# A change to a kernel

A Trainium2 kernel in Tile. Each change is traced through the code before it is run; then its result is given, and at the end why.

## The inputs

From the reference program:

~~~python
D_MODEL = 1024
BATCH = 1
SEQ = 256
DEPTH = 1
ATTN_HEADS = 6
ATTN_HEAD_DIM = 64
ATTN_WIDTH = ATTN_HEADS * ATTN_HEAD_DIM
MOBA_BLOCK = 256
MOBA_TOPK = 3
MOBA_QUERY_CHUNK = 64
SSD_HEADS = 6
SSD_HEAD_DIM = 64
SSD_WIDTH = SSD_HEADS * SSD_HEAD_DIM
SSD_GROUPS = 2
SSD_STATE = 128
SSD_CONV = 4
SSD_CHUNK = 128
XBC_WIDTH = SSD_WIDTH + 2 * SSD_GROUPS * SSD_STATE
POOL_WINDOWS = (2, 4, 8, 16)
POOL_GROUPS = len(POOL_WINDOWS)
POOL_GROUP_DIM = 64
POOL_WIDTH = POOL_GROUPS * POOL_GROUP_DIM
MIX_WIDTH = ATTN_WIDTH + SSD_WIDTH + POOL_WIDTH
IN_PROJ_WIDTH = 3 * ATTN_WIDTH + SSD_WIDTH + XBC_WIDTH + SSD_HEADS + POOL_WIDTH
FFN_HIDDEN = ((8 * D_MODEL // 3 + 255) // 256) * 256
NORM_EPS = 1e-6
NEG_INF = -1e30
CTX_LEN = 256
GRID_W = 64
N_HEADS = 8
HEAD_DIM = 64
D_ATTN = N_HEADS * 2 * HEAD_DIM
D_HYENA = D_MODEL
SHORT_CONV = 3
FILTER_EMB = 33
FILTER_ORDER = 64
DECAY_TARGET = 1e-2
FAST_DECAY_PCT = 0.3
SLOW_DECAY_PCT = 1.5
D_FF = 2816
ROPE_THETA = 10000.0
def setup_inputs(seed=0):
    out = dict(first_inputs(seed))
    for name, value in second_inputs(seed + 1).items():
        if name != "x":
            out[name + "_2"] = value
    return out
def setup_inputs(seed=0):
    import zlib
    import numpy as np
    out = dict(_drawn_inputs(seed))
    spreads = {}
    factors = {'conv_b': 3.688,
     'b_ada_2': 3.528,
     'norm_g_2': 4.758,
     'hy_conv_b_2': 8.0,
     'filt_b1_2': 6.502,
     'filt_b2_2': 5.885,
     'filt_b3_2': 4.794,
     'filt_freq_2': 8.0,
     'lambda_k1_2': 8.0,
     'subln_g_2': 8.0}
    for name, (base, spread) in spreads.items():
        noise = np.random.default_rng([zlib.crc32(name.encode()), seed]).standard_normal(out[name].shape)
        drawn = base * np.exp(spread * noise) if base else spread * noise
        out[name] = jnp.asarray(drawn.astype(out[name].dtype))
    for name, factor in factors.items():
        out[name] = (out[name] * factor).astype(out[name].dtype)
    return out
~~~

## The kernel

This version passes the check below. Parts that the changes do not touch are left out, as marked.

~~~python
import math
from contextlib import ExitStack
import numpy as np
import concourse.bass as bass
import concourse.tile as tile
import concourse.bacc as bacc
from concourse import mybir
from concourse.bass_utils import run_bass_kernel_spmd
F32 = mybir.dt.float32
F32R = mybir.dt.float32r
I32 = mybir.dt.int32
AF = mybir.ActivationFunctionType
OP = mybir.AluOpType
AX = mybir.AxisListType
T = 256
DM = 1024
HID1 = 2816
HID2 = 2816
EPS = 1e-6
NEG = -1e30
LAM_INIT = 0.8 - 0.6 * math.exp(-0.3 * 0)
CHUNK = 256
WIN_BLOCKS = ([("xbc", i) for i in range(7)] + [("z", i) for i in range(3)] + [("p", i) for i in range(2)]
              + [("q", i) for i in range(3)] + [("k", i) for i in range(3)])
WIN_START = {"q": 0, "k": 384, "v": 768, "z": 1152, "xbc": 1536, "dt": 2432, "p": 2438}
def groups_of(npairs, per):
    out = []
    i = 0
    while i < npairs:
        n = min(per, npairs - i)
        out.append((i, n))
        i += n
    return out
class Cols:
    def __init__(self):
        self.n = 0
        self.at = {}
    def add(self, name, n):
        self.at[name] = (self.n, n)
        self.n += n
PARAMS = Cols()
for _name, _n in (("norm_ffn", 8), ("norm_g", 48), ("b_ada", 72),
                  ("conv_w", 28), ("conv_b", 7), ("ssd_norm", 3), ("pool_scale", 2), ("d_skip", 3),
                  ("hy_w", 72), ("hy_b", 24), ("hy_bias", 8), ("fb1", 1), ("fb2", 1), ("fb3", 1),
                  ("ffreq", 1), ("dt_bias", 6), ("a_log", 6), ("subln", 128)):
    PARAMS.add(_name, _n)
def cols(v):
    v = np.asarray(v, dtype=np.float32).reshape(-1, 128)
    return v.T
def rows(v):
    v = np.asarray(v).reshape(1, -1)
    return np.broadcast_to(v, (128, v.shape[1]))
def pad128(v):
    out = np.zeros((128, 1), np.float32)
    out[:v.shape[0], 0] = v
    return out
def kblocks(w):
    k, n = w.shape
    return w.reshape(k // 128, 128, n).transpose(1, 0, 2)
def chunked(w, width=CHUNK):
    k, n = w.shape
    return np.ascontiguousarray(
        w.reshape(k // 128, 128, n // width, width).transpose(2, 1, 0, 3))
def wide(w):
    k, n = w.shape
    return np.ascontiguousarray(
        w.reshape(2, k // 256, 128, n // 512, 512).transpose(3, 0, 2, 1, 4))
def down_groups(w, groups):
    return np.concatenate([wide(w[p0 * 256:(p0 + n) * 256]).reshape(-1) for p0, n in groups])
CAT_ORDER = (4, 5, 6, 7, 3, 0, 1, 2)
# ... lines 71 to 130 left out
def prep(i):
# ... lines 132 to 137 left out
    p = {
        "norm_ffn": cols(g["norm_ffn"]),
        "norm_g": cols(g["norm_g_2"]), "b_ada": cols(g["b_ada_2"]),
        "conv_w": cols(g["conv_w"]), "conv_b": cols(g["conv_b"]), "ssd_norm": cols(g["ssd_norm"]),
        "pool_scale": cols(g["pool_scale"]), "d_skip": cols(np.repeat(g["d_skip"].reshape(-1), 64)),
        "hy_w": cols(g["hy_conv_w_2"]), "hy_b": cols(g["hy_conv_b_2"]), "hy_bias": cols(g["hy_bias_2"]),
        "fb1": pad128(g["filt_b1_2"][0]), "fb2": pad128(g["filt_b2_2"][0]), "fb3": pad128(np.tile(g["filt_b3_2"][0], 2)),
        "ffreq": pad128(np.tile(g["filt_freq_2"][0], 2)), "dt_bias": rows(g["dt_bias"]), "a_log": rows(g["a_log"]),
# ... lines 146 to 155 left out
    a["w_v1"] = np.ascontiguousarray(kblocks(np.concatenate([w_in[:, 1024:1152], w_in[:, 2432:2438]], axis=1)))
    pw = np.zeros((128, 2, 128), np.float32)
    for q in range(4):
        o = 64 * (q % 2)
        pw[o:o + 64, q // 2, o:o + 64] = g["pool_w"][0, q]
    a["pool_w"] = pw
    a["w_out"] = wide(g["w_out"][0].reshape(8, 128, DM)[list(CAT_ORDER)].reshape(DM, DM))
    a["w_gu"] = chunked(g["w_gate_up"][0])
# ... lines 164 to 178 left out
def body(ctx, tc, A, out, dbg=None):
    nc = tc.nc
    V, S, P, PE = nc.vector, nc.scalar, nc.gpsimd, nc.tensor
    dbg = dbg or {}
    cst = ctx.enter_context(tc.tile_pool(name="cst", bufs=1))
    wp = ctx.enter_context(tc.tile_pool(name="wp", bufs=1))
    big = ctx.enter_context(tc.tile_pool(name="big", bufs=1))
    tmp = ctx.enter_context(tc.tile_pool(name="tmp", bufs=1))
    psp = ctx.enter_context(tc.tile_pool(name="psp", bufs=1, space=bass.MemoryType.PSUM))
    NB8 = 13
    def view(t, shape):
        n = 1
        for d_ in shape[1:]:
            n *= d_
        v = t[0:shape[0], 0:n]
        if len(shape) == 3:
            v = v.rearrange("p (a b) -> p a b", a=shape[1])
        elif len(shape) == 4:
            v = v.rearrange("p (a b c) -> p a b c", a=shape[1], b=shape[2])
        elif len(shape) == 5:
            v = v.rearrange("p (a b c d) -> p a b c d", a=shape[1], b=shape[2], c=shape[3])
        return v
    def new(pool, cap, shape, dt, name, tag, bufs):
        return view(pool.tile([128, cap], dt, name=name, tag=tag, bufs=bufs), shape)
    def s8(name, shape, dt=F32):
        return new(big, 2048, shape, dt, name, "s8", NB8)
    def t2(name, shape, dt=F32):
        return new(tmp, 512, shape, dt, name, "t2", 6)
    def t1(name, shape, dt=F32):
        return new(tmp, 256, shape, dt, name, "t1", 6)
    def stat_acc(name):
        return new(tmp, 256, [128, T], F32, name, "stat", 1)
    def tiny(name, shape):
        return new(tmp, 16, shape, F32, name, "tiny", 16)
    def mm_ps(name, shape):
        return new(psp, 512, shape, F32, name, "mm", 4)
    def sm_ps(name, shape):
        return new(psp, 512, shape, F32, name, "sm", 4)
    def show(name, ap):
        if name in dbg:
            nc.sync.dma_start(dbg[name], ap)
    def f(ap):
        return ap.bitcast(F32)
    x = s8("x", [128, 2, DM])
    ident = cst.tile([128, 128], F32, name="ident")
    prm = cst.tile([128, PARAMS.n], F32, name="prm")
    gmix = cst.tile([128, 8], F32, name="gmix")
    for tb in range(2):
        for c in range(2):
            nc.sync.dma_start(x[:, tb, c * 512:c * 512 + 512], A["x"][tb, :, c * 512:c * 512 + 512])
        if tb == 0:
            nc.sync.dma_start(ident, A["ident"])
            nc.sync.dma_start(gmix, A["gmix"])
    def pc(name, j=0, n=1):
        o, _ = PARAMS.at[name]
        return prm[:, o + j:o + j + n]
    ones = cst.tile([128, 128], F32, name="ones")
    V.memset(ones, 1.0)
    def split(src, hi, lo, eng=None):
        S.copy(hi, src)
        (eng or V).tensor_tensor(lo, src, f(hi), op=OP.subtract)
    def chunk(src, kb, w, eng=None, parts=2):
        raw = new(wp, 2048, [128, kb, w], F32, "raw", "raw", 3)
# ... lines 242 to 257 left out
        def get(k, c0, c1):
            i, kk = (0, k) if k < h0 else (1, k - h0)
            return his[i][:, kk, c0:c1], los[i][:, kk, c0:c1]
        return get
    def flat(name, off, kb, w=CHUNK):
        src = A[name]
        return bass.AP(tensor=src.tensor, offset=src.offset + off, ap=[[kb * w, 128], [w, kb], [1, w]])
    def mm3(ps, wpair, xpair, first, last):
        wh, wl = wpair
        xh, xl = xpair
        PE.matmul(ps, wh, xh, start=first, stop=False)
        PE.matmul(ps, wh, xl, start=False, stop=False)
        return PE.matmul(ps, wl, xh, start=False, stop=last)
    def fm_block(ps, get, c0, hh, hl, ks):
        for n, k in enumerate(ks):
            mm = mm3(ps, get(k, c0, c0 + 128), (hh(k), hl(k)), n == 0, n == len(ks) - 1)
        return mm
    def fm_pair(items, hh, hl, ks):
        for n, k in enumerate(ks):
            for ps, get, c0 in items:
                mm3(ps, get(k, c0, c0 + 128), (hh(k), hl(k)), n == 0, n == len(ks) - 1)
    def tm_block(ps, get, w, hh, hl, tb, ks):
        t0 = tb * 128
        for n, k in enumerate(ks):
            wh, wl = get(k, 0, w)
            xh, xl = hh(k)[:, t0:t0 + 128], hl(k)[:, t0:t0 + 128]
            PE.matmul(ps, xh, wh, start=n == 0, stop=False)
            PE.matmul(ps, xh, wl, start=False, stop=False)
            PE.matmul(ps, xl, wh, start=False, stop=n == len(ks) - 1)
    def wide_part(ps, get, hh, hl, tb, k0, n, first, last):
        t0 = tb * 128
        for i in range(n):
            wh, wl = get(i, 0, 512)
            xh, xl = hh(k0 + i)[:, t0:t0 + 128], hl(k0 + i)[:, t0:t0 + 128]
            PE.matmul(ps, xh, wh, start=first and i == 0, stop=False)
            PE.matmul(ps, xh, wl, start=False, stop=False)
            PE.matmul(ps, xl, wh, start=False, stop=last and i == n - 1)
    def kb_of(t):
        return lambda k: t[:, k, :]
    def rsqrt(y, m, n):
        mh = tiny("mh", [128, n])
        q = tiny("nq", [128, n])
        V.tensor_scalar(y.bitcast(I32), m.bitcast(I32), -0.5, 1597463007.0, op0=OP.mult, op1=OP.add)
        V.tensor_scalar(mh, m, -0.5, None, op0=OP.mult)
        for _ in range(3):
            V.tensor_tensor(q, y, y, op=OP.mult)
            V.tensor_tensor(q, q, mh, op=OP.mult)
            V.scalar_tensor_tensor(y, q, 1.5, y, op0=OP.add, op1=OP.mult)
    def sumsq(dst, src, eng=None):
        n = src.shape[-1]
        jk = new(tmp, 512, [128, n], F32, "jq", "t2", 6) if n <= 512 else wada("jq", [128, n])
        if eng is V:
            V.scalar_tensor_tensor(jk, src, 1.0, src, op0=OP.mult, op1=OP.mult, accum_out=dst)
        else:
            S.activation(jk, src, AF.Square, accum_out=dst)
    def rstd(parts, scale=None):
        k = parts.shape[1]
        m = tiny("m", [128, k])
# ... lines 316 to 318 left out
        col = [slice(j, j + 1) for j in range(k)]
        if scale is None:
            for j, c in enumerate(col):
                V.tensor_scalar(m[:, c], parts[:, j, 0:1], parts[:, j, 1:2], EPS * DM, op0=OP.add, op1=OP.add)
        else:
            for j, c in enumerate(col):
                V.tensor_scalar(m[:, c], parts[:, j, 0:1], parts[:, j, 1:2], scale[:, c], op0=OP.add, op1=OP.mult)
            for j, c in enumerate(col):
                V.tensor_scalar(m[:, c], m[:, c], scale[:, c], EPS * DM, op0=OP.mult, op1=OP.add)
        V.tensor_scalar(y.bitcast(I32), m.bitcast(I32), -0.5, 1597463007.0 + 5 * 2 ** 23, op0=OP.mult, op1=OP.add)
        V.tensor_scalar(mh, m, -0.5 / DM, None, op0=OP.mult)
# ... lines 330 to 335 left out
    def by_token(src, r, share=()):
        xn = s8("xn", [128, 2, DM])
        for tb in range(2):
            for c in range(2):
                cs = slice(c * 512, c * 512 + 512)
                if tb == 1 and c in share:
                    V.tensor_scalar(xn[:, tb, cs], src[:, tb, cs], r[tb], None, op0=OP.mult)
                else:
                    S.activation(xn[:, tb, cs], src[:, tb, cs], AF.Copy, scale=r[tb])
        return xn
    def halves(r):
        return [r[:, tb:tb + 1] for tb in range(2)]
    def turn(src, p, ps=None, tbs=(0, 1)):
        if ps is None:
            ps = sm_ps("tr", [128, 2, T])
        for i in range(2):
            b = 2 * p + i
            for tb in tbs:
                PE.transpose(ps[:, i, tb * 128:tb * 128 + 128], src[:, tb, b * 128:b * 128 + 128], ident)
        return ps
    def scaled(ps, p, gcol, shift, hi, lo):
        if shift is None:
            for i in range(2):
                S.activation(hi(2 * p + i), ps[:, i], AF.Copy, scale=gcol(2 * p + i))
                V.scalar_tensor_tensor(lo(2 * p + i), ps[:, i], gcol(2 * p + i), f(hi(2 * p + i)),
                                       op0=OP.mult, op1=OP.subtract)
            return
        t = t2("nt", [128, 2, T])
        for i in range(2):
            b = 2 * p + i
            S.activation(t[:, i], ps[:, i], AF.Identity, bias=shift(b), scale=gcol(b))
            V.tensor_copy(hi(b), t[:, i])
            V.tensor_tensor(lo(b), t[:, i], f(hi(b)), op=OP.subtract)
    def to_features(src, gcol, shift, hi, lo, apart=False):
        if apart:
            ps = [turn(src, p, None, (0,)) for p in range(4)]
        for p in range(4):
            scaled(turn(src, p, ps[p], (1,)) if apart else turn(src, p), p, gcol, shift, hi, lo)
    grows = nc.dram_tensor("grows", [4, DM], F32, kind="Internal").ap()
    def row_of(dst, col, i):
        nc.sync.dma_start(bass.AP(tensor=grows.tensor, offset=grows.offset + i * DM, ap=[[1, 128], [128, 8]]), col)
        nc.sync.dma_start(dst, bass.AP(tensor=grows.tensor, offset=grows.offset + i * DM, ap=[[0, 128], [1, DM]]))
    def bcast_tok(r):
        ps = sm_ps("rb", [128, T])
        for j in range(2):
            b = t1("rbc", [128, 128])
            V.tensor_copy(b, r[:, j:j + 1].to_broadcast([128, 128]))
            PE.matmul(ps[:, j * 128:j * 128 + 128], b, ident, start=True, stop=True)
        return ps
    def pair_new(nm):
        return s8(nm + "h", [128, 8, T], F32R), s8(nm + "l", [128, 8, T], F32R)
    def wada(name, shape):
        return new(tmp, DM, shape, F32, name, "wada", 3)
    hh, hl = pair_new("hx")
    K8 = list(range(8))
    HH, HL = kb_of(hh), kb_of(hl)
# ... lines 392 to 403 left out
    mod = cst.tile([128, 72], F32, name="mod")
    modc = cst.tile([128, 40], F32, name="modc")
    def ada(j0, j1):
        for c in range(j0, j1):
            w = wada("wada", [128, DM])
            nc.sync.dma_start(w, A["w_ada"][c])
            if c < 40:
                jk = wada("jk", [128, DM])
                V.scalar_tensor_tensor(jk, w, 1.0, cc[:, 1], op0=OP.mult, op1=OP.mult, accum_out=modc[:, c:c + 1])
            V.scalar_tensor_tensor(w, w, 1.0, cc[:, 0], op0=OP.mult, op1=OP.mult, accum_out=mod[:, c:c + 1])
    kscr = nc.dram_tensor("kscr", [128, 4, DM], F32, kind="Internal").ap()
    fs = cst.tile([128, 8], F32, name="fsum")
    def hyena_filter():
# ... lines 417 to 427 left out
        MAGIC = 12582912.0
        for l in range(3):
            M_ = 128 if l == 2 else 64
            wl_ = fw[0:kk, 2:4].rearrange("p a b -> p (a b)") if l == 2 else fw[0:kk, l]
            ps = sm_ps("fm", [M_, T])
            PE.matmul(ps, wl_, cur[0:kk], start=True, stop=True)
            y = t1("fy", [M_, T])
            V.tensor_scalar(y, ps, pc(("fb1", "fb2", "fb3")[l])[0:M_], pc("ffreq")[0:M_], op0=OP.add, op1=OP.mult)
            n = t1("fn", [M_, T])
            V.tensor_scalar(n, y, 1.0 / (2 * math.pi), MAGIC, op0=OP.mult, op1=OP.add)
            V.tensor_scalar(n, n, MAGIC, None, op0=OP.subtract)
            for cst_ in (C1, C2, C3):
                V.scalar_tensor_tensor(y, n, -cst_, y, op0=OP.mult, op1=OP.add)
# ... lines 441 to 451 left out
        for hf in range(2):
# ... lines 453 to 455 left out
            for tb in range(2):
                dec = t2("dec", [128, 512])
                nc.sync.dma_start(dec, A["decay"][:, tb, cs])
                pf = sm_ps("pf", [128, 512])
                PE.matmul(pf, cur[0:64, tb * 128:tb * 128 + 128], fw4[0:64, cs], start=True, stop=True)
                pb = sm_ps("pb", [128, 512])
                PE.matmul(pb, cur[64:128, tb * 128:tb * 128 + 128], fw4[64:128, cs], start=True, stop=True)
                a = t2("fa", [128, 512])
# ... lines 464 to 467 left out
                V.tensor_tensor(fsd[:, 0, tb], a, dec, op=OP.add)
                V.tensor_tensor(fsd[:, 1, tb], a, dec, op=OP.subtract)
                S.activation(a, a, AF.Abs)
                S.activation(dec, dec, AF.Abs)
                V.tensor_tensor(a, a, dec, op=OP.add)
                fab.append(a)
                yield
            psn = sm_ps("psn", [128, 4])
            for c in range(4):
                for tb in range(2):
# ... lines 478 to 484 left out
        for hf, fsd in enumerate(fsds):
            cs = slice(hf * 512, hf * 512 + 512)
            for i in range(2):
                parts = []
                for par in (i, 1 - i):
                    ps = sm_ps("ks", [128, 512])
                    PE.matmul(ps, tf[:, 2 * par + i], fsd[:, i, par], start=True, stop=True)
                    kt = t2("kt", [128, 512])
# ... lines 493 to 495 left out
                P.tensor_tensor(ks, parts[0], parts[1], op=OP.add)
                P.tensor_tensor(parts[0], parts[0], parts[1], op=OP.subtract)
                for m, k_ in enumerate((ks, parts[0])):
                    nc.sync.dma_start(kscr[:, 2 * i + m, cs], k_)
# ... lines 500 to 511 left out
    def evac_win(ps, items):
        for j, (nm, i) in enumerate(items):
            src = ps[j]
            if nm == "xbc":
                u_ = t1("xu", [128, T])
                V.tensor_tensor(u_, src, rb0, op=OP.mult)
                src = u_
                t = t1("cv", [128, T])
                S.activation(t, src, AF.Identity, bias=pc("conv_b", i), scale=pc("conv_w", 3 * 7 + i))
                for k in range(3):
                    d = 3 - k
                    V.scalar_tensor_tensor(t[:, d:], src[:, :T - d], pc("conv_w", k * 7 + i), t[:, d:],
                                           op0=OP.mult, op1=OP.add)
                S.activation(xc[:, i], t, AF.Silu)
            elif nm == "q":
                V.scalar_tensor_tensor(qk1[:, i], src, 0.125, rb0, op0=OP.mult, op1=OP.mult)
            elif nm == "k":
                V.tensor_tensor(qk1[:, 3 + i], src, rb0, op=OP.mult)
            elif nm == "p":
                V.tensor_tensor(pl[:, i, 16:], src, rb0, op=OP.mult)
            else:
                V.tensor_tensor(z1[:, i], src, rb0, op=OP.mult)
                S.activation(z1[:, i], z1[:, i], AF.Silu)
    win_mm = {}
    def win_chunk(c):
        get = chunk(A["w_in"][c], 8, 256, (None, P if c in (1,2,3,4,5,6,7,8,) else None)) if c else get0
        if c == 0:
            ps = [mm_ps("win", [128, T]) for _ in range(2)]
            fm_pair([(ps[ob], get, ob * 128) for ob in range(2)], HH, HL, K8)
        else:
            ps = mm_ps("win", [128, 2, T])
            ps = [ps[:, ob] for ob in range(2)]
            for ob in range(2):
                mm = fm_block(ps[ob], get, ob * 128, HH, HL, K8)
            win_mm[c] = mm.ins
        evac_win(ps, WIN_BLOCKS[2 * c:2 * c + 2])
    def v_chunk(nm, w):
        getv = chunk(A[nm], 8, w, (None, P))
        ps = mm_ps("p" + nm, [128, 2, w])
        for tb in range(2):
            tm_block(ps[:, tb], getv, w, HH, HL, tb, K8)
        return ps
    def bc6(ap):
        return ap[:, None, :].to_broadcast([128, 2, 6])
    win_chunk(0)
    tri = cst.tile([128, 128], F32, name="tri")
    smask = cst.tile([128, 128], F32, name="smask")
    amask = cst.tile([128, 256], F32, name="amask")
    rope = cst.tile([128, 2, T], F32, name="rope")
    win_chunk(1)
    next(filt)
    win_chunk(2)
    ps = v_chunk("w_v1", 134)
    nc.sync.dma_start(tri, A["tri"])
    nc.sync.dma_start(smask, A["smask"])
    for tb in range(2):
        S.activation(v1[:, tb, 256:384], ps[:, tb, 0:128], AF.Copy, scale=r0[:, tb:tb + 1])
        V.scalar_tensor_tensor(dtr[:, tb], ps[:, tb, 128:134], r0[:, tb:tb + 1], pc("dt_bias", 0, 6),
                               op0=OP.mult, op1=OP.add)
    win_chunk(3)
    win_chunk(4)
    ab = tiny("ab", [128, 2, 6])
    V.scalar_tensor_tensor(ab, dtr, -1.0, dtr, op0=OP.mult, op1=OP.min)
    S.activation(ab, ab, AF.Exp)
    al = tiny("al", [128, 6])
    S.activation(al, pc("a_log", 0, 6), AF.Exp)
    den = tiny("den", [128, 2, 6])
    V.tensor_scalar(den, ab, 2.0, None, op0=OP.add)
    V.reciprocal(den, den)
    V.tensor_tensor(ab, ab, den, op=OP.mult)
    s2_ = tiny("s2", [128, 2, 6])
    V.tensor_tensor(s2_, ab, ab, op=OP.mult)
    pol = tiny("pol", [128, 2, 6])
    V.tensor_scalar(pol, s2_, 2.0 / 17, None, op0=OP.mult)
    for kk in (15, 13, 11, 9, 7, 5, 3):
        V.scalar_tensor_tensor(pol, pol, 2.0 / kk, s2_, op0=OP.add, op1=OP.mult)
    V.scalar_tensor_tensor(pol, pol, 2.0, ab, op0=OP.add, op1=OP.mult)
    dt = tiny("dt", [128, 2, 6])
    V.scalar_tensor_tensor(dt, dtr, 0.0, pol, op0=OP.max, op1=OP.add)
    dta = tiny("dta", [128, 2, 6])
    V.scalar_tensor_tensor(dta, dt, -1.0, bc6(al), op0=OP.mult, op1=OP.mult)
    ps = sm_ps("acu", [128, 2, 6])
    for c in range(2):
        with tc.issue_after(win_mm[4]):
            PE.matmul(ps[:, c], tri, dta[:, c], start=True, stop=True)
    acum = tiny("acum", [128, 2, 6])
    V.tensor_copy(acum, ps)
    ps = sm_ps("tot", [128, 6])
    PE.matmul(ps, ones, dta[:, 0], start=True, stop=True)
    dend = tiny("dend", [128, 6])
    V.tensor_tensor(dend, ps, acum[:, 0], op=OP.subtract)
    S.activation(dend, dend, AF.Exp)
    ssb = s8("ssb", [128, 2048])
    xdt = [ssb[:, 384 * i:384 * i + 384].rearrange("p (a b) -> p a b", a=6) for i in range(2)]
    xdd = ssb[:, 768:1152].rearrange("p (a b) -> p a b", a=6)
    prev = ssb[:, 1152:1536].rearrange("p (a b) -> p a b", a=6)
    GT = ssb[:, 1536:2048].rearrange("p (a b) -> p a b", a=4)
    for c in range(2):
        ps = sm_ps("xT", [128, 6, 64])
        for b in range(3):
            PE.transpose(ps[:, 2 * b:2 * b + 2].rearrange("p a c -> p (a c)"), xc[:, b, c * 128:c * 128 + 128], ident)
        V.tensor_tensor(xdt[c], ps, dt[:, c, :, None].to_broadcast([128, 6, 64]), op=OP.mult)
    V.tensor_tensor(xdd, xdt[0], dend[:, :, None].to_broadcast([128, 6, 64]), op=OP.mult)
    ps = sm_ps("bT", [128, 2, 128])
    for g in range(2):
        PE.transpose(ps[:, g], xc[:, 3 + g, 0:128], ident)
    bT = t1("bT", [128, 2, 128])
    S.copy(bT, ps)
    ps = sm_ps("stt", [128, 6, 64])
    for g in range(2):
        PE.matmul(ps[:, 3 * g:3 * g + 3].rearrange("p a c -> p (a c)"), bT[:, g],
                  xdd[:, 3 * g:3 * g + 3].rearrange("p a c -> p (a c)"), start=True, stop=True)
    S.copy(prev, ps)
    ps = sm_ps("G", [128, 4, 128])
    for g in range(2):
        for c in range(2):
            PE.matmul(ps[:, 2 * g + c], xc[:, 3 + g, c * 128:c * 128 + 128], xc[:, 5 + g, c * 128:c * 128 + 128],
                      start=True, stop=True)
    S.copy(GT, ps)
    def ssd_decay(h):
        g = h // 3
        psa = sm_ps("psa", [128, 2, 128])
        for c in range(2):
            db = t1("db", [128, 128])
            V.tensor_copy(db, dta[:, c, h:h + 1].to_broadcast([128, 128]))
            PE.matmul(psa[:, c], db, tri, start=True, stop=True)
        M = t2("M", [128, 3, 128])
        S.activation(M[:, 2], psa[:, 1], AF.Exp)
        for c in range(2):
            V.scalar_tensor_tensor(M[:, c], psa[:, c], acum[:, c, h:h + 1], smask, op0=OP.subtract, op1=OP.add)
        S.activation(M[:, 0:2], M[:, 0:2], AF.Exp)
        V.tensor_tensor(M[:, 2], M[:, 2], xc[:, 5 + g, 128:256], op=OP.mult)
        V.tensor_tensor(M[:, 0:2], M[:, 0:2], GT[:, 2 * g:2 * g + 2], op=OP.mult)
        return M
    Ms = {0: ssd_decay(0)}
    for b in range(3):
        psy = sm_ps("psy", [128, T])
        for hh_ in range(2):
            h = 2 * b + hh_
            o = 64 * hh_
            if h < 5:
                Ms[h + 1] = ssd_decay(h + 1)
            M = Ms.pop(h)
            PE.matmul(psy[o:o + 64, 0:128], xdt[0][:, h], M[:, 0], start=True, stop=True)
            PE.matmul(psy[o:o + 64, 128:256], xdt[1][:, h], M[:, 1], start=True, stop=False)
            PE.matmul(psy[o:o + 64, 128:256], prev[:, h], M[:, 2], start=False, stop=True)
        V.scalar_tensor_tensor(xc[:, b], xc[:, b], pc("d_skip", b), psy, op0=OP.mult, op1=OP.add)
    next(filt)
    win_chunk(5)
    next(filt)
    csrc = A["cc"]
    nc.sync.dma_start(cc, bass.AP(tensor=csrc.tensor, offset=csrc.offset, ap=[[0, 128], [DM, 2], [1, DM]]))
    S.activation(cc, cc, AF.Silu)
    nc.sync.dma_start(amask, A["amask"])
    nc.sync.dma_start(rope, A["rope"])
    ch, cl = pair_new("cat")
    gsel = cst.tile([128, 3, 2], F32, name="gsel")
    V.memset(gsel, 0.0)
    V.memset(gsel[:, 0, 0:1], 1.0)
    V.memset(gsel[0:64, 1, 0:1], 1.0)
    V.memset(gsel[64:128, 1, 1:2], 1.0)
    V.memset(gsel[:, 2, 1:2], 1.0)
    ys = z1
    sq = wada("ysq", [128, 3, T])
    for b in range(3):
        V.tensor_tensor(ys[:, b], xc[:, b], z1[:, b], op=OP.mult)
        S.activation(sq[:, b], ys[:, b], AF.Square)
    ps = sm_ps("gst", [128, 2, 2])
    for tb in range(2):
        for b in range(3):
            PE.matmul(ps[:, tb], sq[:, b, tb * 128:tb * 128 + 128], gsel[:, b], start=b == 0, stop=b == 2)
    m = tiny("m", [128, 2, 2])
    V.tensor_scalar(m, ps, 1.0 / 192, EPS, op0=OP.mult, op1=OP.add)
    r = tiny("r", [128, 2, 2])
    rsqrt(r.rearrange("p a b -> p (a b)"), m.rearrange("p a b -> p (a b)"), 4)
    rbs = []
    for tb in range(2):
        RB = t2("RB", [128, 2, 192])
        V.tensor_copy(RB, r[:, tb, :, None].to_broadcast([128, 2, 192]))
        rbs.append(RB.rearrange("p a b -> p (a b)"))
    for b in range(3):
        ps = sm_ps("rbg", [128, T])
        for tb in range(2):
            PE.matmul(ps[:, tb * 128:tb * 128 + 128], rbs[tb][:, b * 128:b * 128 + 128], ident, start=True, stop=True)
        t = t1("nt", [128, T])
        V.scalar_tensor_tensor(t, ys[:, b], pc("ssd_norm", b), ps, op0=OP.mult, op1=OP.mult)
        split(t, ch[:, 3 + b], cl[:, 3 + b])
    pinv = t2("pinv", [128, 2, T])
    nc.sync.dma_start(pinv, A["pinv"])
    pw = cst.tile([128, 2, 128], F32, name="pw")
    nc.sync.dma_start(pw, A["pool_w"])
    A0, A1 = plm[:, 1], plm[:, 2]
    D = slice(16, 16 + T)
    def sh(n):
        return slice(16 - n, 16 + T - n)
    P.tensor_tensor(A0[:, :, D], pl[:, :, D], pl[:, :, sh(1)], op=OP.add)
    P.tensor_tensor(A1[64:128, 0, D], A0[64:128, 0, D], A0[64:128, 0, sh(2)], op=OP.add)
    P.tensor_tensor(A1[:, 1, D], A0[:, 1, D], A0[:, 1, sh(2)], op=OP.add)
    P.tensor_copy(A1[0:64, 0, D], A0[0:64, 0, D])
    P.tensor_tensor(A0[:, 1, D], A1[:, 1, D], A1[:, 1, sh(4)], op=OP.add)
    P.tensor_tensor(A1[64:128, 1, D], A0[64:128, 1, D], A0[64:128, 1, sh(8)], op=OP.add)
    P.tensor_copy(A1[0:64, 1, D], A0[0:64, 1, D])
    P.tensor_tensor(A1[:, :, D], A1[:, :, D], pinv, op=OP.mult)
    P.tensor_tensor(A1[:, :, D], A1[:, :, D], pl[:, :, D], op=OP.subtract)
    for b in range(2):
        ps = sm_ps("pp", [128, T])
        PE.matmul(ps, pw[:, b], A1[:, b, D], start=True, stop=True)
        S.activation(ch[:, 6 + b], ps, AF.Copy, scale=pc("pool_scale", b))
        V.scalar_tensor_tensor(cl[:, 6 + b], ps, pc("pool_scale", b), f(ch[:, 6 + b]), op0=OP.mult, op1=OP.subtract)
    for c in (6, 7, 8):
        win_chunk(c)
    ps = v_chunk("w_v0", 256)
    for tb in range(2):
        S.activation(v1[:, tb, 0:256], ps[:, tb], AF.Copy, scale=r0[:, tb:tb + 1])
    def att_soft(h):
        b, o = h // 2, 64 * (h % 2)
        sc = sm_ps("sc", [128, 3, 128])
        PE.matmul(sc[:, 0], qk1[o:o + 64, b, 0:128], qk1[o:o + 64, 3 + b, 0:128], start=True, stop=True)
        PE.matmul(sc[:, 1:3].rearrange("p a c -> p (a c)"), qk1[o:o + 64, b, 128:256], qk1[o:o + 64, 3 + b, :],
                  start=True, stop=True)
        sm = t2("sm", [128, 3, 128])
        nm = tiny("nm", [128, 2])
        ssum = tiny("ssum", [128, 2])
        for i, (c0, c1) in enumerate(((1, 3), (0, 1))):
            w = sm[:, c0:c1].rearrange("p a c -> p (a c)")
            V.tensor_tensor(w, sc[:, c0:c1].rearrange("p a c -> p (a c)"), amask[:, 128 * i:256], op=OP.add)
            V.tensor_reduce(nm[:, i:i + 1], w, axis=AX.X, op=OP.max, negate=True)
            S.activation(w, w, AF.Exp, bias=nm[:, i:i + 1], accum_out=ssum[:, i:i + 1])
        V.reciprocal(ssum, ssum)
        for i, (c0, c1) in enumerate(((1, 3), (0, 1))):
            w = sm[:, c0:c1].rearrange("p a c -> p (a c)")
            if i:
                V.tensor_scalar(w, w, ssum[:, i:i + 1], None, op0=OP.mult)
            else:
                S.mul(w, w, ssum[:, i:i + 1])
        return sm
    Ps = {0: att_soft(0)}
    for b in range(3):
        po = sm_ps("po", [128, T])
        for hh_ in range(2):
            h = 2 * b + hh_
            o = 64 * hh_
            if h < 5:
                Ps[h + 1] = att_soft(h + 1)
            next(filt, None)
            sm = Ps.pop(h)
            pt = sm_ps("pt", [128, 3, 128])
            for i in range(3):
                PE.transpose(pt[:, i], sm[:, i], ident)
            PT = t2("PT", [128, 3, 128])
            S.copy(PT, pt)
            PE.matmul(po[o:o + 64, :], v1[:, 0, h * 64:h * 64 + 64], PT[:, 0:2].rearrange("p a c -> p (a c)"),
                      start=True, stop=False)
            PE.matmul(po[o:o + 64, 128:256], v1[:, 1, h * 64:h * 64 + 64], PT[:, 2], start=False, stop=True)
        split(po, ch[:, b], cl[:, b])
    show("cat_h", f(ch))
    show("cat_l", f(cl))
    CH, CL = (lambda i: ch[:, CAT_ORDER[i]]), (lambda i: cl[:, CAT_ORDER[i]])
    sq1 = tiny("sq1", [128, 2, 2])
    hh, hl = pair_new("hf")
    HFH, HFL = kb_of(hh), kb_of(hl)
    wps = {(c, tb): mm_ps("wo", [128, 512]) for c in range(2) for tb in range(2)}
    for half in range(2):
        for c in range(2):
            get = chunk(A["w_out"][c, half], 4, 512, P)
            for tb in range(2):
                wide_part(wps[c, tb], get, CH, CL, tb, 4 * half, 4, half == 0, half == 1)
                if half:
                    d = x[:, tb, c * 512:c * 512 + 512]
                    V.tensor_tensor(d, d, wps[c, tb], op=OP.add)
                    sumsq(sq1[:, tb, c:c + 1], d)
    show("x1", x)
    xn = by_token(x, halves(rstd(sq1)), (0, 1))
    for _ in range(5):
        next(filt, None)
    to_features(xn, lambda b: pc("norm_ffn", b), None, HFH, HFL)
    for _ in filt:
        pass
    show("fs", fs)
    def up_single(h_, wname, npairs, p, hid, q, eng):
        SH, SL = h_
        ga = chunk(A[wname][p], 8, 256, eng if p == 0 else None)
        ua = chunk(A[wname][npairs + p], 8, 256, eng if p == 0 else None)
        pg = mm_ps("pg", [128, 2, T])
        pu = mm_ps("pu", [128, 2, T])
        if p == 0:
            for ob in range(2):
                fm_pair([(pg[:, ob], ga, ob * 128), (pu[:, ob], ua, ob * 128)], SH, SL, K8)
        else:
            for ps, get in ((pg, ga), (pu, ua)):
                for ob in range(2):
                    fm_block(ps[:, ob], get, ob * 128, SH, SL, K8)
        a = new(tmp, 512, [128, 2, T], F32, "sg", "sg", 2)
        S.activation(a, pg, AF.Silu)
        ins = V.tensor_tensor(a, a, pu, op=OP.mult)
        split(a, hid[q // 2][:, q % 2, 0], hid[q // 2][:, q % 2, 1])
        return ins
    def up_joint(jh, jl, wname, npairs, p, hid, q):
        ga = chunk(A[wname][p], 8, 256)
        ua = chunk(A[wname][npairs + p], 8, 256)
        pg = [mm_ps("pg", [128, 512]) for _ in range(2)]
        pu = [mm_ps("pu", [128, 512]) for _ in range(2)]
        if p == 0:
            for s_ in (1, 0):
                cs = slice(s_ * T, s_ * T + T)
                SH, SL = (lambda k: jh(k)[:, cs]), (lambda k: jl(k)[:, cs])
                for ob in range(2):
                    fm_pair([(pg[ob][:, cs], ga, ob * 128), (pu[ob][:, cs], ua, ob * 128)], SH, SL, K8)
        else:
            for ps, get in ((pg, ga), (pu, ua)):
                for ob in range(2):
                    fm_block(ps[ob], get, ob * 128, jh, jl, K8)
        for ob in range(2):
            a = new(tmp, 512, [128, 512], F32, "sg", "sg", 2)
            S.activation(a, pg[ob], AF.Silu)
            ins = V.tensor_tensor(a, a, pu[ob], op=OP.mult)
            split(a, hid[q][:, 0, ob], hid[q][:, 1, ob])
        return ins
    def piece(wdn, off, n, c, half, eng=None):
        return chunk(flat(wdn, off + (2 * c + half) * n * 128 * 512, n, 512), n, 512, eng)
    def down(wdn, off, kb, streams, first, last, tail=False, eng=None, ahead={}):
        n = kb // 2
        def load(c, half, eng=None):
            return ahead.get((c, half)) or piece(wdn, off, n, c, half, eng)
        if tail:
            (h_, l_), sink = streams[0]
            ps = {(c, tb): mm_ps("pd", [128, 512]) for c in range(2) for tb in range(2)}
            for c in range(2):
                get = load(c, 0)
                for tb in range(2):
                    wide_part(ps[c, tb], get, h_, l_, tb, 0, n, True, False)
            gets = [load(c, 1) for c in range(2)]
            for tb in range(2):
                for c in range(2):
                    wide_part(ps[c, tb], gets[c], h_, l_, tb, n, n, False, True)
                    sink(ps[c, tb], c, tb, first, last)
            return
        for c in range(2):
            ps = {(i, tb): mm_ps("pd", [128, 512]) for i in range(len(streams)) for tb in range(2)}
            for half in range(2):
                get = load(c, half, eng if c == 1 else None)
                for i, ((h_, l_), sink) in enumerate(streams):
                    for tb in range(2):
                        wide_part(ps[i, tb], get, h_, l_, tb, half * n, n, half == 0, half == 1)
                        if half:
                            sink(ps[i, tb], c, tb, first, last)
    def ffn_single(h_, wup, wdn, npairs, groups, sink, each=None, hook=None, tail=False, eng=None):
        off = 0
        for gi, (p0, n) in enumerate(groups):
            hid = [s8("hid", [128, 2, 2, 2, T], F32R) for _ in range((n + 1) // 2)]
            for q in range(n):
                ins = up_single(h_, wup, npairs, p0 + q, hid, q, eng)
                if each:
                    with tc.issue_after(ins.ins):
                        each(p0 + q)
            acc = (lambda k: hid[k // 4][:, (k // 2) % 2, 0, k % 2], lambda k: hid[k // 4][:, (k // 2) % 2, 1, k % 2])
            last = gi == len(groups) - 1
            if last and hook:
                hook()
            down(wdn, off, 2 * n, [(acc, sink)], gi == 0, last, tail and last)
            off += 2 * n * 128 * DM
    ADA1 = (1, 1, 2, 1, 2, 1, 2, 1, 2, 1, 2)
    ADA2 = (5, 6, 6, 6, 6, 6, 6, 6, 6, 3, 0)
    acc_ = [0]
    def ada_next(n):
        j0, j1 = acc_[0], acc_[0] + n
        if n == 0:
            return
        ada(j0, j1)
        acc_[0] = j1
        V.tensor_tensor(mod[:, j0:j1], mod[:, j0:j1], pc("b_ada", j0, n), op=OP.add)
        if j0 < 40:
            j1 = min(j1, 40)
            V.tensor_tensor(modc[:, j0:j1], modc[:, j0:j1], pc("b_ada", j0, j1 - j0), op=OP.add)
    def a_col(nm, m_, sc_, g_):
        t = cst.tile([128, 8], F32, name=nm)
        V.scalar_tensor_tensor(t, m_[:, 8 * sc_:8 * sc_ + 8], 1.0, pc("norm_g", 8 * g_, 8), op0=OP.add, op1=OP.mult)
        return lambda b: t[:, b:b + 1]
    def sh_col(m_, k):
        return lambda b: m_[:, 8 * k + b:8 * k + b + 1]
    def g_col(nm, m_, k, g_, half):
        t = cst.tile([128, 8], F32, name=nm)
        V.scalar_tensor_tensor(t, m_[:, 8 * k:8 * k + 8], 0.5 if half else 1.0, pc("norm_g", 8 * g_, 8),
                               op0=OP.mult, op1=OP.mult)
        return t
    cx = s8("ctx", [128, 2, DM])
    for tb in range(2):
        nc.sync.dma_start(cx[:, tb], A["ctx"][tb])
    joint = []
    def jpart(i, s_):
        return lambda k: joint[2 * i + k // 4][:, k % 4, s_ * T:s_ * T + T]
    def ctx_norm():
        joint.extend(s8("j", [128, 4, 512], F32R) for _ in range(4))
        sq = tiny("sqc", [128, 2, 2])
        for tb in range(2):
            for c in range(2):
                sumsq(sq[:, tb, c:c + 1], cx[:, tb, c * 512:c * 512 + 512])
        to_features(by_token(cx, halves(rstd(sq))), a_col("Ac0", modc, 1, 0), sh_col(modc, 0), jpart(0, 1), jpart(1, 1))
    sq2, sq2g = tiny("sq2", [128, 2, 2]), tiny("sq2g", [128, 2, 2])
    fin = {}
    def sink1(ps, c, tb, first, last):
        cs = slice(c * 512, c * 512 + 512)
        d = x[:, tb, cs]
        V.tensor_tensor(d, d, ps, op=OP.add)
        if last:
            if not fin:
                fin["g"] = s8("gfin", [128, 2048])[:, 0:DM]
                src = A["gfin"]
                nc.sync.dma_start(fin["g"], bass.AP(tensor=src.tensor, offset=src.offset, ap=[[0, 128], [1, DM]]))
                fin["x"] = s8("xg", [128, 2, DM])
            g = fin["x"][:, tb, cs]
            V.tensor_tensor(g, d, fin["g"][:, cs], op=OP.mult)
            sumsq(sq2[:, tb, c:c + 1], d)
            sumsq(sq2g[:, tb, c:c + 1], g)
    ffn_single((HFH, HFL), "w_gu", "w_dn", HID1 // 256, GRP1, sink1,
               each=lambda p: ada_next(ADA1[p]), hook=ctx_norm)
    show("x2", x)
    xg = fin["x"]
    r1 = rstd(sq2)
    r12 = rstd(sq2g, r1)
    V.tensor_tensor(r12, r12, r1, op=OP.mult)
    to_features(by_token(xg, halves(r12), (0, 1)), a_col("Ax0", mod, 1, 0), sh_col(mod, 0), jpart(0, 0), jpart(1, 0))
    for tb in range(2):
        S.activation(x[:, tb], xg[:, tb], AF.Copy, scale=r1[:, tb:tb + 1])
    show("xs", x)
    def post_norm(acc, r, res, tb, to=None, sqn=None, eng=None):
        for c in range(2):
            cs = slice(c * 512, c * 512 + 512)
            d = res[:, tb, cs]
            V.scalar_tensor_tensor(d, acc[:, tb, cs], r, d, op0=OP.mult, op1=OP.add)
            if to is not None:
                nc.sync.dma_start(to[tb, :, cs], d)
            if sqn is not None:
                sumsq(sqn[:, tb, c:c + 1], d, eng)
    def next_input(acc, sq, res, acol, scol, h_, apart=False):
        sqn = tiny("sqn", [128, 2, 2])
        if apart:
            r = [rstd(sq[:, tb:tb + 1]) for tb in range(2)]
            rn = []
            for tb in range(2):
                post_norm(acc, r[tb], res, tb, None, sqn, (V, None)[tb])
                rn.append(rstd(sqn[:, tb:tb + 1]))
        else:
            r = halves(rstd(sq))
            for tb in range(2):
                post_norm(acc, r[tb], res, tb, None, sqn)
            rn = halves(rstd(sqn))
        to_features(by_token(res, rn, (0,) if apart else (0, 1)), acol, scol, kb_of(h_[0]), kb_of(h_[1]), apart)
    def into_mixer(nm, acc, sq, res, m_):
        h_ = pair_new("hm" + nm)
        next_input(acc, sq, res, a_col("A2" + nm, m_, 4, 2), sh_col(m_, 3), h_)
        return h_
# ... lines 964 to 966 left out
        def sink(ps, c, tb, first, last):
            cs = slice(c * 512, c * 512 + 512)
            d = acc[:, tb, cs]
            if first:
                S.copy(d, ps)
            else:
                V.tensor_tensor(d, d, ps, op=OP.add)
            if last:
                sumsq(sq[:, tb, c:c + 1], d)
                V.tensor_tensor(d, d, row()[:, cs], op=OP.mult)
# ... lines 977 to 1008 left out
    HH, HL, CHH, CHL = kb_of(hh), kb_of(hl), kb_of(hch), kb_of(hcl)
# ... lines 1010 to 1017 left out
    nlam = cst.tile([128, 1], F32, name="nlam")
    V.scalar_tensor_tensor(nlam, lam[:, 0:1], -1.0, lam[:, 1:2], op0=OP.mult, op1=OP.add)
    V.tensor_scalar(nlam, nlam, LAM_INIT, None, op0=OP.subtract)
    sg = cst.tile([128, 128], F32, name="sg8")
    V.tensor_scalar(sg, pc("subln", 0, 128), 1.0 - LAM_INIT, None, op0=OP.mult)
    def rotate(dst, ps, scale, eng):
        w = wada("rot", [128, 2, 2, T])
        src, sw = w[:, 0], w[:, 1]
        if scale is None:
            S.copy(src, ps)
        else:
            S.mul(src, ps, scale)
        V.stream_shuffle(sw, src, [(i + 16) % 32 for i in range(32)])
        eng.tensor_tensor(sw, sw, rope[:, None, 1, :].to_broadcast([128, 2, T]), op=OP.mult)
        eng.tensor_tensor(src, src, rope[:, None, 0, :].to_broadcast([128, 2, T]), op=OP.mult)
        eng.tensor_tensor(dst, src, sw, op=OP.add)
# ... lines 1034 to 1036 left out
        ps = mm_ps("pq", [128, 2, T])
# ... lines 1038 to 1040 left out
    LOW, HIGH = slice(0, 64), slice(64, 128)
    def proj_kv(c):
        kk = s8("kk", [128, 2, 2, 2 * T], F32R)
        get = chunk(A["w_in2"][16 + c], 8, 256)
        def stack(src, c0):
            d0, d1 = kk[:, 0, :, c0:c0 + T], kk[:, 1, :, c0:c0 + T]
            S.copy(d0[LOW], src[LOW])
            V.tensor_tensor(d0[HIGH], src[LOW], f(d0[LOW]), op=OP.subtract)
            S.copy(d1[HIGH], src[HIGH])
            V.tensor_tensor(d1[LOW], src[HIGH], f(d1[HIGH]), op=OP.subtract)
        ps = mm_ps("pk", [128, 2, T])
        for ob in range(2):
# ... lines 1053 to 1056 left out
        ps = mm_ps("pkc", [128, 2, T])
# ... lines 1058 to 1065 left out
        S.copy(qq[LOW, 1], src[HIGH])
        V.tensor_tensor(qq[LOW, 2], src[LOW], f(qq[LOW, 0]), op=OP.subtract)
        V.tensor_tensor(qq[HIGH, 2], src[HIGH], f(qq[HIGH, 1]), op=OP.subtract)
        vv = wada("vc", [128, 2, 2, 256])
        get = chunk(A["w_in2"][20 + c], 8, 256)
# ... lines 1071 to 1077 left out
    def diff_soft(kk, qq, hh_, qb):
# ... lines 1079 to 1082 left out
        for mp in range(2):
            r_ = (LOW, HIGH)[mp]
            sc = sm_ps("dsc", [128, 512])
            PE.matmul(sc, qq[:, mp, hh_, qs], kk[:, mp, hh_, :], start=True, stop=False)
            PE.matmul(sc, qq[r_, 2, hh_, qs], kk[r_, mp, hh_, :], start=False, stop=True)
# ... lines 1088 to 1097 left out
    def flush(n):
        while len(waiting) > n:
            waiting.pop(0)()
    def heads(c, kk, qq, vv):
# ... lines 1102 to 1105 left out
        def values(h, qb, PT):
            po = sm_ps("dpo", [128, 128])
            for i in range(4):
                PE.matmul(po, PT[:, i], vv[:, i // 2, i % 2, h * 128:h * 128 + 128], start=i == 0, stop=i == 3)
            S.copy(o[:, h, qb], po)
            jk = t1("jo", [128, 128])
            S.activation(jk, po, AF.Square, accum_out=ss[:, 2 * h + qb:2 * h + qb + 1])
        def finish():
            V.tensor_scalar(ss, ss, 1.0 / 128, EPS, op0=OP.mult, op1=OP.add)
            rr = tiny("rr", [128, 4])
            rsqrt(rr, ss, 4)
            ps = sm_ps("oT", [128, 2, T])
            for h, qb in todo:
                V.scalar_tensor_tensor(o[:, h, qb], o[:, h, qb], rr[:, 2 * h + qb:2 * h + qb + 1], sg,
                                       op0=OP.mult, op1=OP.mult)
                PE.transpose(ps[:, h, qb * 128:qb * 128 + 128], o[:, h, qb], ident)
            split(ps, oh[:, 2 * c:2 * c + 2], ol[:, 2 * c:2 * c + 2])
        for n, (h, qb) in enumerate(todo):
            if n + 1 < len(todo):
                soft[todo[n + 1]] = diff_soft(kk, qq, *todo[n + 1])
            p = soft.pop((h, qb))
            pt = sm_ps("dpt", [128, 4, 128])
            for i in range(4):
                PE.transpose(pt[:, i], p[:, i * 128:i * 128 + 128], ident)
            PT = new(tmp, 512, [128, 4, 128], F32, "dPT", "sg", 2)
# ... lines 1131 to 1142 left out
    def conv3(dst, src, blk):
        S.activation(dst, src, AF.Identity, bias=pc("hy_b", blk), scale=pc("hy_w", 24 + blk))
        V.scalar_tensor_tensor(dst[:, 1:], src[:, :T - 1], pc("hy_w", blk), dst[:, 1:], op0=OP.mult, op1=OP.add)
        V.scalar_tensor_tensor(dst[:, :T - 1], src[:, 1:], pc("hy_w", 48 + blk), dst[:, :T - 1],
                               op0=OP.mult, op1=OP.add)
    def hy_chunk(c):
        get = chunk(A["w_in2"][c], 8, 256)
        ps = mm_ps("pz", [128, 2, T])
        for ob in range(2):
            fm_block(ps[:, ob], get, ob * 128, HH, HL, K8)
        return ps
    for c in range(4):
        ps = hy_chunk(4 + c)
        for ob in range(2):
            conv3(u[:, 2 * c + ob], ps[:, ob], 8 + 2 * c + ob)
        ps = hy_chunk(8 + c)
# ... lines 1159 to 1169 left out
    def conv_time(qc):
        ps = sm_ps("uTp", [128, 2, 2, 128])
        for par in range(2):
            for c in range(2):
                PE.transpose(ps[:, par, c], u[:, 2 * qc + c, par::2], ident)
        uTs[qc] = t2("uT", [128, 2, 256])
        S.copy(uTs[qc].rearrange("p a (b c) -> p a b c", b=2), ps)
        for blk in (2 * qc, 2 * qc + 1):
            P.tensor_scalar(u[:, blk], u[:, blk], pc("hy_bias", blk), None, op0=OP.mult)
    def conv_freq(qc):
        uT = uTs.pop(qc)
        kq = wada("kq", [128, 4, 256])
        nc.sync.dma_start(kq, kscr[:, :, qc * 256:qc * 256 + 256])
        pa = sm_ps("pre", [128, 2, 256])
        pb = sm_ps("pim", [128, 2, 256])
        for i, par, dst in ((0, 0, pa[:, 0]), (1, 1, pa[:, 1]), (0, 1, pb[:, 0]), (1, 0, pb[:, 1])):
            PE.matmul(dst, tf[:, 2 * par + i], uT[:, par], start=True, stop=True)
        KA, KB = kq[:, 0:2], kq[:, 2:4]
# ... lines 1188 to 1190 left out
        w, sp = wsp[:, 0], wsp[:, 1]
        for m, op in enumerate((OP.add, OP.subtract)):
            V.tensor_tensor(w[:, :, m], ta, pb, op=op)
        tb_ = t2("tb", [128, 2, 256])
        tc_ = t2("tc", [128, 2, 256])
        V.tensor_tensor(ta, w[:, 0], KA, op=OP.mult)
        P.tensor_tensor(tb_, w[:, 1], KB, op=OP.mult)
        V.tensor_tensor(ta, ta, tb_, op=OP.subtract)
        P.tensor_tensor(tc_, w[:, 0], KB, op=OP.mult)
        V.tensor_tensor(tb_, w[:, 1], KA, op=OP.mult)
        V.tensor_tensor(tb_, tb_, tc_, op=OP.add)
        for i, y in enumerate((ta, tb_)):
            for m, op in ((i, OP.add), (1 - i, OP.subtract)):
                V.tensor_tensor(sp[:, m, i], y[:, 0], y[:, 1], op=op)
        sps[qc] = sp
    def conv_back(qc):
        sp = sps.pop(qc)
        for c in range(2):
            blk = 2 * qc + c
            ps = sm_ps("yfm", [128, 2, 128])
            for par in range(2):
                for i in range(2):
# ... lines 1213 to 1219 left out
    STAGES = {0: ((0, 0), ), 1: ((1, 0), ), 3: ((2, 0), (0, 1), ), 4: ((1, 1), ), 6: ((2, 1), (0, 2), ), 7: ((1, 2), ), 9: ((2, 2), (0, 3), ), 10: ((1, 3), ), 12: ((2, 3), )}
    done = [0]
    def between():
        for stage, qc in STAGES.get(done[0], ()):
            (conv_time, conv_freq, conv_back)[stage](qc)
        done[0] += 1
    for c in range(4):
        ps = hy_chunk(c)
# ... lines 1228 to 1234 left out
    def gate(nm, base):
        th = s8(nm, [128, 8, T])
        for c in range(4):
            get = chunk(A["w_in2"][base + c], 8, 256)
            ps = mm_ps("pgt", [128, 2, T])
            for ob in range(2):
                fm_block(ps[:, ob], get, ob * 128, HH, HL, K8)
            S.activation(th[:, 2 * c:2 * c + 2], ps, AF.Tanh, scale=0.5)
            between()
        return th
# ... lines 1245 to 1247 left out
        ps = mm_ps("pda", [128, 2, T])
# ... lines 1249 to 1251 left out
        V.scalar_tensor_tensor(d, d, 1.0, ps, op0=OP.add, op1=OP.mult)
# ... lines 1253 to 1261 left out
    for c in range(4):
        get = chunk(A["w_hy"][c], 8, 256)
        ps = mm_ps("phy", [128, 2, T])
# ... lines 1265 to 1267 left out
        V.scalar_tensor_tensor(d, d, 1.0, ps, op0=OP.add, op1=OP.mult)
        V.tensor_tensor(d, d, th[0][:, 2 * c:2 * c + 2], op=OP.add)
        S.mul(mh_[:, 2 * c:2 * c + 2], d, 0.5)
        V.scalar_tensor_tensor(ml_[:, 2 * c:2 * c + 2], d, 0.5, f(mh_[:, 2 * c:2 * c + 2]),
                               op0=OP.mult, op1=OP.subtract)
    MH, ML = kb_of(mh_), kb_of(ml_)
    yo = s8("yo", [128, 2, DM])
# ... lines 1275 to 1292 left out
def kernel(**inputs):
    arrays = prep(inputs)
    nc = bacc.Bacc("TRN2", target_bir_lowering=False, num_devices=1)
    A = {}
    feed = {}
    for k, v in arrays.items():
        nm = "in_" + k + "_dram"
        A[k] = nc.dram_tensor(nm, v.shape, F32, kind="ExternalInput").ap()
        feed[nm] = v
    out = nc.dram_tensor("out_0_dram", (2, 128, DM), F32, kind="ExternalOutput").ap()
# ... lines 1303 to 1307 left out
~~~

## The check

Each version is built for the chip and then run in the instruction-level simulator with its race detector on. The run must end, and the outputs must be finite and agree with the reference within bounds. A version can fail by a data race, a semaphore race, a deadlock, NaN or inf, wrong values, a read of memory that it has not written, or a refusal by the build. The simulator fills memory that was never written with NaN and refuses most reads of bytes that still belong to an earlier tile. Tile gives a tile its slot at its first write; tiles of one tag take their slots in the order in which the code first writes them, while other ready work may be reordered; a deadlock over slots is found when the kernel is built. The race detector takes semaphore waits and drains, with what follows from them, as order. Queue order serves between TensorE's matmuls and transposes, except in the row-tile case below; on another engine it does not order a compute instruction's write after an earlier compute instruction's read, whatever the distance. It also counts as data races, when nothing orders them, two engines on one PSUM bank and 32-partition quadrant, reads included; two matmuls from different row tiles of one tiling mode into one bank and quadrant; and two Pool instructions in which different Q7 cores both read or both write the same 16 partitions, the cores being counted from each operand's start partition. A wait on an engine's compute instruction covers its earlier compute instructions. Most reads of SBUF or PSUM bytes last written under another tensor's name are refused, padding included.

## Change 1, to the kernel above

~~~diff
--- before.py
+++ after.py
@@ -713,11 +713,6 @@
     P.tensor_copy(A1[0:64, 1, D], A0[0:64, 1, D])
     P.tensor_tensor(A1[:, :, D], A1[:, :, D], pinv, op=OP.mult)
     P.tensor_tensor(A1[:, :, D], A1[:, :, D], pl[:, :, D], op=OP.subtract)
-    for b in range(2):
-        ps = sm_ps("pp", [128, T])
-        PE.matmul(ps, pw[:, b], A1[:, b, D], start=True, stop=True)
-        S.activation(ch[:, 6 + b], ps, AF.Copy, scale=pc("pool_scale", b))
-        V.scalar_tensor_tensor(cl[:, 6 + b], ps, pc("pool_scale", b), f(ch[:, 6 + b]), op0=OP.mult, op1=OP.subtract)
     for c in (6, 7, 8):
         win_chunk(c)
     ps = v_chunk("w_v0", 256)
@@ -754,6 +749,12 @@
             if h < 5:
                 Ps[h + 1] = att_soft(h + 1)
             next(filt, None)
+            if h == 2:
+                for b in range(2):
+                    ps = sm_ps("pp", [128, T])
+                    PE.matmul(ps, pw[:, b], A1[:, b, D], start=True, stop=True)
+                    S.activation(ch[:, 6 + b], ps, AF.Copy, scale=pc("pool_scale", b))
+                    V.scalar_tensor_tensor(cl[:, 6 + b], ps, pc("pool_scale", b), f(ch[:, 6 + b]), op0=OP.mult, op1=OP.subtract)
             sm = Ps.pop(h)
             pt = sm_ps("pt", [128, 3, 128])
             for i in range(3):
~~~

### Trace

1. The diff has two hunks.
   - Hunk 1 removes the two-trip pool projection block that stood ahead of `win_chunk(6..8)`. It held two "sm" PSUM tiles `pp`, reads of `pw` and `A1`, and writes to `ch[:, 6 + b]` and `cl[:, 6 + b]`.
   - Hunk 2 puts the same lines into the attention loop under `if h == 2:`, after `next(filt, None)` and before `sm = Ps.pop(h)`. It rebinds the names `b` and `ps`.

2. Names: does the inner `for b in range(2)` spoil the outer `for b in range(3)`? With `h = 2 * b + hh_`, h=2 occurs at b=1, hh_=0. The inner loop runs b=0, then b=1, and leaves b=1. The outer value was 1, so it is restored by coincidence. The trip hh_=1 computes h = 2*1+1 = 3 and o = 64. The closing `split(po, ch[:, b], cl[:, b])` writes block 1. The next outer trip takes b=2 from its iterator. Blocks 0, 1 and 2 are each written once.

3. Other names: `h` and `o` are set before the block and do not use the inner `b` again on the trip h=2. `att_soft(3)` was called already and has its own local `b`. `ps` last held the w_v0 result, whose reads into `v1` precede the loop. No later printed line reads that old `ps`: attention uses `sc`, `pt` and `po`, and w_out uses `wps`. `D`, `A1` and `pw` are not rebound between the two places; the filter is a function with its own locals.

4. Data into the moved matmul: the last Pool writes are `P.tensor_tensor(A1[:, :, D], A1[:, :, D], pl[:, :, D], op=OP.subtract)` and its predecessors, still earlier in the code. `pw` is loaded by DMA before them. Tile derives both read-after-write edges, so `PE.matmul(ps, pw[:, b], A1[:, b, D])` reads written bytes of the same tile. K=128, M=128, N=256 fp32 is 1 KiB of one 2 KiB bank, within the Trainium skill's PSUM page limit of one bank per matmul output.

5. Does anything read `ch[:, 6]` or `ch[:, 7]` too early? `CAT_ORDER` starts 4, 5, 6, 7, so w_out half 0 reads them. That call stands after the whole attention loop, so the moved writes precede it in traced order. Between the old and new positions, only block 0 (after h=1) of `ch` and `cl` is touched; blocks 3..5 are written earlier. Block 0 comes from `split(po, ...)` at b=0, a disjoint column range.

6. PSUM slots, "sm" with 4 bufs: around h=2 the first writes run `sc` for head 3, any filter tiles of that step, `pp` 0, `pp` 1, `pt`, `po`. Although `po` for b=1 is created earlier, its first write comes after `pt`, so it holds no slot during the block. The `po` of b=0 ends with its split. Each `pp` is freed by one ScalarE copy and one VectorE operation. The latter waits for the former through `f(ch[:, 6 + b])`, so the two engines do not meet in one bank. Neither needs a "t2" slot or any later tile, so no waiting cycle arises here.

7. Neighbouring TensorE work: head 3's scores use partitions 64..127 as a row tile, in their own slot. A `pp` reusing such a slot waits for the VectorE reads of the scores, which follow those matmuls. That leaves no row-tile conflict.

8. Longer life of `plm`: its allocation is in left-out lines. If it is an "s8" tile it now lives through w_v0 and heads 0 to 2. Could a filter tile need its slot first? By then the users of `ssb`, `xc` and the `hx` pair precede the loop, so their slots come free. `pair_new("hf")` stands after attention. Even a filter write waiting on that slot would not block the `pp` matmul, which has no dependence on it. The hyena_filter lines that allocate are partly left out.

9. Weighing: the arithmetic, operands and destinations are unchanged. The riskiest item is the shadowed `b`, closed by the inner loop ending on 1 exactly when the outer value is 1. The riskiest access is the late read of `A1`, closed by Tile's dependency on the Pool subtract. The remaining doubt is slot pressure in unprinted filter lines. The forecast is that the version passes.

Verdict before the run: it passes the check (chance of passing: 91 in 100).

### Result

The version passed the check.

## Why change 1 passed

A near version read memory that it had not written, or went out of bounds:

~~~text
RuntimeError: Attempt to read data for sbuf tensor cath_881 (id: 127) accessed memory that's uninitialized
~~~

From that version to this one:

~~~diff
--- before.py
+++ after.py
@@ -750,5 +750,5 @@
                 Ps[h + 1] = att_soft(h + 1)
             next(filt, None)
-            if h == 1:
+            if h == 2:
                 for b in range(2):
                     ps = sm_ps("pp", [128, T])
~~~

The weak place is the inner `for b in range(2)`, which rebinds the outer block index. Python restores nothing, so after the inner loop `b` is 1. The later line `split(po, ch[:, b], cl[:, b])` uses that value. Under `if h == 2:` the outer `b` is already 1 (h = 2 * 1 + 0), so block 1 is written as intended; the trips b=0 and b=2 never meet the inner loop. The condition `h == 2` keeps it right.

The near version had `if h == 1:`. There the outer `b` is 0 and `hh_` is 1, so the split that follows at once writes block 1 instead of block 0. The next outer trip writes block 1 again, and nothing writes `ch[:, 0]`. The output projection reads it through `CAT_ORDER`, whose sixth entry is 0, in the second half. The message agrees: `cath_881` is the tile that `pair_new("cat")` names, read while uninitialized.

The rule is in the code: an inner loop's variable outlives it, and each of blocks 0 to 2 has that split as its only writer. The move is otherwise sound: `A1` and `pw` are written before the new place, and the output projection reads blocks 6 and 7 only after the attention loop.

On a chip. No chip run of this version is shown, and a pass in the simulator leaves that open.

The trace in hindsight. The forecast was right. Step 2 decided it: it ran `h = 2 * b + hh_` by hand, found that the inner loop leaves `b` at 1 exactly where the outer value is 1, and saw that the match was a coincidence. The near version shows that one head earlier it fails. Steps 1, 2, 4 and 6 hold. Step 8 claims too much where it says that a filter write waiting on the slot of `plm` "would not block the `pp` matmul": tiles of the tag "sm" are first written in code order, so an earlier filter tile of that tag which depended on such a write would hold `pp` back. Step 8 also rested on left-out lines: the tag of `plm` and the tiles of `hyena_filter` are only partly printed. The result settles that doubt for this version: neither the longer life of `A1` nor the filter's slots caused a deadlock or a stale read.

To carry over. When a block with its own loop is moved into another loop, compare the loop variable names, and work out what the outer name holds at each use after the inserted block, on the exact trip where it runs.
